# A change to a kernel

A Trainium2 kernel in Tile. Each change is traced through the code before it is run; then its result is given, and at the end why.

## The reference

~~~python
import jax, jax.numpy as jnp
from jax import lax
import numpy as np
D_MODEL = 1024
BATCH = 1
SEQ = 512
DEPTH = 1
N_RET_HEADS = 8
RET_HEAD_DIM = D_MODEL // N_RET_HEADS
RET_WIDTH = N_RET_HEADS * RET_HEAD_DIM
RET_CHUNK = 128
ROPE_BASE = 10000.0
CONV_WIDTH = D_MODEL
CONV_GROUPS = 8
CONV_K = 3
FFN_HIDDEN = -(-8 * D_MODEL // (3 * 256)) * 256
EPS = 1e-6
N_MOD = 6
IN_SPLITS = [RET_WIDTH, RET_WIDTH, RET_WIDTH, RET_WIDTH,
             CONV_WIDTH, CONV_WIDTH, CONV_WIDTH,
             D_MODEL, D_MODEL]
IN_COLS = sum(IN_SPLITS)
kernel_name = "hybrid_retention_shortconv_block"
def rmsnorm(x, g):
    xf = x.astype(jnp.float32)
    y = xf * lax.rsqrt(jnp.mean(xf * xf, axis=-1, keepdims=True) + EPS)
    return (y * g.astype(jnp.float32)).astype(x.dtype)
def head_layernorm(y):
    yf = y.astype(jnp.float32)
    mu = jnp.mean(yf, axis=-1, keepdims=True)
    var = jnp.mean((yf - mu) ** 2, axis=-1, keepdims=True)
    return ((yf - mu) * lax.rsqrt(var + EPS)).astype(y.dtype)
def modulate(h, shift, scale):
    return h * (1.0 + scale[:, None, :]) + shift[:, None, :]
def rope(t, cos, sin):
    t1, t2 = jnp.split(t, 2, axis=-1)
    out = jnp.concatenate([t1 * cos - t2 * sin, t1 * sin + t2 * cos], axis=-1)
    return out.astype(t.dtype)
def retention_chunkwise(q, k, v, log_gamma):
    B, S, H, d = q.shape
    N = S // RET_CHUNK
    def to_chunks(t):
        return t.reshape(B, N, RET_CHUNK, H, t.shape[-1]).transpose(0, 3, 1, 2, 4)
    qc, kc, vc = to_chunks(q), to_chunks(k), to_chunks(v)
    idx = jnp.arange(RET_CHUNK, dtype=jnp.float32)
    rel = idx[:, None] - idx[None, :]
    lg = log_gamma[:, None, None]
    dmask = jnp.where(rel >= 0, jnp.exp(lg * jnp.maximum(rel, 0.0)), 0.0)
    scores = jnp.einsum('bhncd,bhnmd->bhncm', qc, kc) * dmask[None, :, None]
    inner = jnp.einsum('bhncm,bhnme->bhnce', scores, vc)
    zeta = jnp.exp(log_gamma[:, None] * (RET_CHUNK - 1 - idx)[None, :])
    kv = jnp.einsum('bhncd,bhnce->bhnde', kc * zeta[None, :, None, :, None], vc)
    chunk_decay = jnp.exp(log_gamma * RET_CHUNK)[None, :, None, None]
    def step(R, kv_n):
        return R * chunk_decay + kv_n, R
    _, R_prev = lax.scan(step, jnp.zeros_like(kv[:, :, 0]), kv.transpose(2, 0, 1, 3, 4))
    R_prev = R_prev.transpose(1, 2, 0, 3, 4)
    xi = jnp.exp(log_gamma[:, None] * (idx + 1.0)[None, :])
    cross = jnp.einsum('bhncd,bhnde->bhnce', qc, R_prev) * xi[None, :, None, :, None]
    out = inner + cross
    return out.transpose(0, 2, 3, 1, 4).reshape(B, S, H, vc.shape[-1])
def setup_inputs(seed: int = 0) -> dict:
    key = jax.random.key(seed)
    ks = jax.random.split(key, 20)
    D = D_MODEL
    nrm = lambda k, shape, fan_in, s=1.0: s * jax.random.normal(k, shape, jnp.float32) * fan_in ** -0.5
    x = jax.random.normal(ks[0], (BATCH, SEQ, D), jnp.float32)
    c = jax.random.normal(ks[1], (BATCH, D), jnp.float32)
    positions = jnp.broadcast_to(jnp.arange(SEQ, dtype=jnp.int32)[None, :], (BATCH, SEQ))
    return {
        "x": x,
        "c": c,
        "positions": positions,
        "ada_w": nrm(ks[2], (DEPTH, D, N_MOD * D), D, 0.1),
        "ada_b": 0.02 * jax.random.normal(ks[3], (DEPTH, N_MOD * D), jnp.float32),
        "norm_mix_g": 1.0 + 0.02 * jax.random.normal(ks[4], (DEPTH, D), jnp.float32),
        "w_in": nrm(ks[5], (DEPTH, D, IN_COLS), D),
        "conv_w": nrm(ks[6], (DEPTH, CONV_K, CONV_WIDTH), CONV_K),
        "ret_w_out": nrm(ks[7], (DEPTH, RET_WIDTH, D), RET_WIDTH),
        "conv_w_out": nrm(ks[8], (DEPTH, CONV_WIDTH, D), CONV_WIDTH),
        "mix_w_out": nrm(ks[9], (DEPTH, D, D), D),
        "norm_ffn_g": 1.0 + 0.02 * jax.random.normal(ks[10], (DEPTH, D), jnp.float32),
        "ffn_w_gate": nrm(ks[11], (DEPTH, D, FFN_HIDDEN), D),
        "ffn_w_up": nrm(ks[12], (DEPTH, D, FFN_HIDDEN), D),
        "ffn_w_down": nrm(ks[13], (DEPTH, FFN_HIDDEN, D), FFN_HIDDEN),
        "final_norm_g": 1.0 + 0.02 * jax.random.normal(ks[14], (D,), jnp.float32),
    }
def reference(x, c, positions, ada_w, ada_b, norm_mix_g, w_in, conv_w, ret_w_out,
              conv_w_out, mix_w_out, norm_ffn_g, ffn_w_gate, ffn_w_up, ffn_w_down,
              final_norm_g):
    B, S, D = x.shape
    H, d = N_RET_HEADS, RET_HEAD_DIM
    log_gamma = jnp.log(1.0 - 2.0 ** (-5.0 - jnp.arange(H, dtype=jnp.float32)))
    inv_freq = 1.0 / (ROPE_BASE ** (jnp.arange(0, d, 2, dtype=jnp.float32) / d))
    ang = positions.astype(jnp.float32)[..., None] * inv_freq
    cos, sin = jnp.cos(ang)[:, :, None, :], jnp.sin(ang)[:, :, None, :]
    split_pts = list(np.cumsum(IN_SPLITS)[:-1])
    cs = jax.nn.silu(c)
    for l in range(DEPTH):
        mod = cs @ ada_w[l] + ada_b[l]
        sh_m, sc_m, gt_m, sh_f, sc_f, gt_f = jnp.split(mod, N_MOD, axis=-1)
        h = modulate(rmsnorm(x, norm_mix_g[l]), sh_m, sc_m)
        proj = h @ w_in[l]
        q, k, v, g_ret, b_cv, c_cv, u_cv, g_a, g_b = jnp.split(proj, split_pts, axis=-1)
        q = rope(q.reshape(B, S, H, d), cos, sin)
        k = rope(k.reshape(B, S, H, d), cos, sin) * (d ** -0.5)
        v = v.reshape(B, S, H, d)
        y_ret = head_layernorm(retention_chunkwise(q, k, v, log_gamma)).reshape(B, S, RET_WIDTH)
        y_a = (jax.nn.silu(g_ret) * y_ret) @ ret_w_out[l]
        u = c_cv * u_cv
        u_pad = jnp.pad(u, ((0, 0), (CONV_K - 1, 0), (0, 0)))
        w = conv_w[l]
        conv = u_pad[:, 0:S] * w[0]
        for tap in range(1, CONV_K):
            conv = conv + u_pad[:, tap:tap + S] * w[tap]
        y_b = (b_cv * conv) @ conv_w_out[l]
        merged = jax.nn.sigmoid(g_a) * y_a + jax.nn.sigmoid(g_b) * y_b
        x = x + gt_m[:, None, :] * (merged @ mix_w_out[l])
        h = modulate(rmsnorm(x, norm_ffn_g[l]), sh_f, sc_f)
        f = (jax.nn.silu(h @ ffn_w_gate[l]) * (h @ ffn_w_up[l])) @ ffn_w_down[l]
        x = x + gt_f[:, None, :] * f
    return rmsnorm(x, final_norm_g)
_drawn_inputs = setup_inputs
def setup_inputs(seed=0):
    import zlib
    import numpy as np
    out = dict(_drawn_inputs(seed))
    spreads = {}
    factors = {'ada_b': 3.287,
     'norm_mix_g': 8.0,
     'ret_w_out': 2.746,
     'norm_ffn_g': 64.0,
     'final_norm_g': 8.292}
    for name, (base, spread) in spreads.items():
        noise = np.random.default_rng([zlib.crc32(name.encode()), seed]).standard_normal(out[name].shape)
        drawn = base * np.exp(spread * noise) if base else spread * noise
        out[name] = __import__('jax').numpy.asarray(drawn.astype(out[name].dtype))
    for name, factor in factors.items():
        out[name] = (out[name] * factor).astype(out[name].dtype)
    return out
~~~

## The kernel

This version passes the check below.

~~~python
import math
from contextlib import ExitStack
import numpy as np
import concourse.bass as bass
import concourse.tile as tile
from concourse import mybir
from concourse.masks import make_identity
from concourse._compat import with_exitstack
F32 = mybir.dt.float32
F32R = mybir.dt.float32r
BF16 = mybir.dt.bfloat16
I32 = mybir.dt.int32
AF = mybir.ActivationFunctionType
ALU = mybir.AluOpType
AX = mybir.AxisListType
P = 128
S = 512
D = 1024
H = 8
KT = D // P
NT = S // P
FFN = 2816
NF = FFN // P
EPS = 1e-6
TWOPI = 2.0 * math.pi
MAGIC = 1.5 * 2.0**23
HALF = 0.4999999
COL = {n: i * D for i, n in enumerate(("q", "k", "v", "g", "b", "c", "u", "ga", "gb"))}
ADA = {n: i * D for i, n in enumerate(("sh_m", "sc_m", "gt_m", "sh_f", "sc_f", "gt_f"))}
def inv_two_pi_parts():
    from fractions import Fraction
    rest = Fraction("0.15915494309189533576888376337251436203445964574045644874766734405889679763")
    parts = []
    for _ in range(5):
        m, e = math.frexp(float(rest))
        p = math.ldexp(round(m * 4096), e - 12)
        parts.append(p)
        rest -= Fraction(p)
    return parts
class InTurn:
    def __init__(self, tc, engine):
        self.tc, self.engine, self.strict, self.last = tc, engine, False, None
    def __getattr__(self, name):
        op = getattr(self.engine, name)
        def run(*args, **kw):
            if self.strict and self.last is not None:
                with self.tc.issue_after(self.last.ins):
                    self.last = op(*args, **kw)
            else:
                self.last = op(*args, **kw)
            return self.last
        return run
@with_exitstack
def block_kernel(ctx, tc, x, c, positions, ada_w, ada_b, norm_mix_g, w_in, conv_w, ret_w_out,
                 conv_w_out, mix_w_out, norm_ffn_g, ffn_w_gate, ffn_w_up, ffn_w_down,
                 final_norm_g, inv_freq, decay, out):
    nc = tc.nc
    pe, vec, act, pool = (InTurn(tc, e) for e in (nc.tensor, nc.vector, nc.scalar, nc.gpsimd))
    mm, transpose = pe.matmul, pe.transpose
    cp = ctx.enter_context(tc.tile_pool(name="cp", bufs=1))
    hp = ctx.enter_context(tc.tile_pool(name="hp", bufs=1))
    wp = ctx.enter_context(tc.tile_pool(name="wp", bufs=4))
    tp = ctx.enter_context(tc.tile_pool(name="tp", bufs=32))
    sp = ctx.enter_context(tc.tile_pool(name="sp", bufs=4))
    ps = ctx.enter_context(tc.tile_pool(name="ps", bufs=4, space=bass.MemoryType.PSUM))
    def slot(name, dt=F32, shape=None):
        return tp.tile(shape or [P, S], dt, tag="slot", name=name)
    def scr(name, dt=F32, shape=None):
        return tp.tile(shape or [P, S], dt, tag="scr", bufs=12, name=name)
    def misc(name, dt=F32):
        return tp.tile([P, S], dt, tag="misc", bufs=6, name=name)
    def acc(name):
        return ps.tile([P, S], F32, tag="acc", bufs=4, name=name)
    def aux(name, shape=None):
        return ps.tile(shape or [P, S], F32, tag="aux", bufs=2, name=name)
    def pv(name):
        return ps.tile([P, S], F32, tag="pv", bufs=2, name=name)
    def load_raw(src, k0, nk, n0, nn, name):
        t = wp.tile([P, nk, nn], F32, tag="raw", bufs=3, name=name)
        with tc.issue_after(load_raw.last.ins):
            load_raw.last = nc.sync.dma_start(
                t, src[k0 * P:(k0 + nk) * P, n0:n0 + nn].rearrange("(k p) n -> p k n", p=P))
        return t
    def split(view, shape, name, eng=None):
        hi = wp.tile(shape, F32R, tag="hi", name=name + "_h")
        act.copy(hi, view)
        lo = wp.tile(shape, F32R, tag="lo", name=name + "_l")
        (eng or vec).tensor_tensor(lo, view, hi.bitcast(F32), ALU.subtract)
        return hi, lo
    def split_act(src, name, hi=None, lo=None, eng=None):
        hi = slot(name + "_h", F32R) if hi is None else hi
        lo = slot(name + "_l", F32R) if lo is None else lo
        act.copy(hi, src)
        (eng or vec).tensor_tensor(lo, src, hi.bitcast(F32), ALU.subtract)
        return hi, lo
    def mm3(o, wh, wl, xh, xl, first, last):
        mm(o, lhsT=wl, rhs=xh, start=first, stop=False)
        mm(o, lhsT=wh, rhs=xl, start=False, stop=False)
        mm(o, lhsT=wh, rhs=xh, start=False, stop=last)
    small = nc.gpsimd
    rows = cp.tile([P, P], F32, name="rows")
    vec.memset(rows, 0.0)
    R_ADA, R_GM, R_GF, R_CW = 0, 48, 56, 64
    small.dma_start(rows[0:48], ada_b.rearrange("o (r p) -> (o r) p", p=P))
    small.dma_start(rows[48:56], norm_mix_g.rearrange("o (r p) -> (o r) p", p=P))
    small.dma_start(rows[56:64], norm_ffn_g.rearrange("o (r p) -> (o r) p", p=P))
    small.dma_start(rows[64:88], conv_w.rearrange("o t (r p) -> (o t r) p", p=P))
    ident = cp.tile([P, P], F32, name="ident")
    make_identity(nc, ident)
    eps_t = cp.tile([P, 1], F32, name="eps_t")
    nc.gpsimd.memset(eps_t, EPS)
    ones32 = cp.tile([P, P], F32, name="ones32")
    nc.gpsimd.memset(ones32, 1.0)
    blk = cp.tile([P, P], F32, name="blk")
    nc.gpsimd.memset(blk, 0.0)
    nc.gpsimd.memset(blk[0:64, 0:64], 1.0)
    nc.gpsimd.memset(blk[64:128, 64:128], 1.0)
    HS = S // 2
    c_sb = cp.tile([P, KT], F32, name="c_sb")
    nc.sync.dma_start(c_sb, c.rearrange("o (p k) -> (o p) k", p=P))
    small = nc.gpsimd
    ivf = cp.tile([P, 1], F32, name="ivf")
    small.dma_start(ivf, inv_freq.rearrange("(f o) -> f o", o=1))
    posi = cp.tile([P, HS], I32, name="posi")
    for i in range(2):
        small.dma_start(posi[64 * i:64 * i + 64],
                        positions[0, HS * i:HS * (i + 1)].partition_broadcast(64))
    x2 = x[0].rearrange("(t p) (h n) -> t h p n", p=P, n=S)
    cs = cp.tile([P, KT], F32, name="cs")
    act.activation(cs, c_sb, AF.Silu)
    warm = cp.tile([P, 1], F32, name="warm")
    with tc.issue_after(act.last.ins):
        act.activation(warm, eps_t, AF.Sqrt)
    blkr = cp.tile([P, P], F32R, name="blkr")
    act.copy(blkr, blk)
    onesr = cp.tile([P, P], F32R, name="onesr")
    act.copy(onesr, ones32)
    vecs = []
    def rows_by_feature():
        tr = aux("tr_rows")
        transpose(tr[:, 0:P], rows, ident)
        vecs.append(cp.tile([P, P], F32, name="vecs"))
        act.copy(vecs[0], tr[:, 0:P])
    aw = ada_w[0].rearrange("(p k) n -> p k n", p=P)
    aw6 = ada_w[0].rearrange("(p k) (s n) -> p k s n", p=P, n=D)
    def ada_sum(pieces, n, name):
        a = sp.tile([P, n], F32, tag="adaacc", bufs=2, name=f"acc_{name}")
        for k, piece in enumerate(pieces):
            m = n // len(piece)
            for i, w in enumerate(piece):
                o = a[:, i * m:(i + 1) * m]
                if k == 0:
                    vec.tensor_scalar_mul(o, w, cs[:, 0:1])
                else:
                    vec.scalar_tensor_tensor(o, w, cs[:, k:k + 1], o, ALU.mult, ALU.add)
        return a
    mod = {}
    for f in ("m", "f"):
        mod["a_" + f] = cp.tile([P, KT], F32, name="a_" + f)
        mod["s_" + f] = cp.tile([P, KT], F32, name="s_" + f)
    ada_raw = {}
    ADA_PE = (0,)
    def ada_load(f, j, n):
        s0 = 0 if f == "m" else 3
        cols = slice(j * P, (j + n) * P)
        pieces = []
        if f == "m":
            raw = wp.tile([P, KT, 2, P], F32, tag="raw", bufs=3, name=f"ada_{f}{j}")
            for k in range(0, KT, 4):
                for i in range(2):
                    load_raw.last = nc.sync.dma_start(raw[:, k:k + 4, i],
                                                      aw6[:, k:k + 4, s0 + i, cols])
            pieces = [[raw[:, k].rearrange("p s n -> p (s n)")] for k in range(KT)]
        else:
            for k in range(0, KT, 4):
                raw = wp.tile([P, 4, 2, n * P], F32, tag="raw", bufs=3, name=f"ada_{f}{j}_{k}")
                for i in range(2):
                    load_raw.last = nc.sync.dma_start(raw[:, :, i], aw6[:, k:k + 4, s0 + i, cols])
                pieces += [[raw[:, q].rearrange("p s n -> p (s n)")] for q in range(4)]
        ada_raw[f, j] = pieces
    def mod_vecs(f, j, n):
        pieces = ada_raw.pop((f, j))
        pt = aux(f"mod_{f}{j}")
        if f == "m" and j in ADA_PE:
            for i in range(2):
                for k in range(KT):
                    mm(pt[:, i:i + 1], lhsT=pieces[k][0][:, i * P:(i + 1) * P], rhs=cs[:, k:k + 1],
                       start=k == 0, stop=k == KT - 1)
        else:
            a = ada_sum(pieces, 2 * n * P, f"{f}{j}")
            for i in range(2 * n):
                mm(pt[:, i:i + 1], lhsT=a[:, i * P:(i + 1) * P], rhs=ones32[:, 0:1],
                   start=True, stop=True)
        if not vecs:
            rows_by_feature()
        r0 = R_ADA + ADA["sc_" + f] // P + j
        r1 = R_ADA + ADA["sh_" + f] // P + j
        g0 = (R_GM if f == "m" else R_GF) + j
        av = mod["a_" + f][:, j:j + n]
        vec.tensor_tensor(av, pt[:, n:2 * n], vecs[0][:, r0:r0 + n], ALU.add)
        vec.scalar_tensor_tensor(av, av, 1.0, vecs[0][:, g0:g0 + n], ALU.add, ALU.mult)
        vec.tensor_tensor(mod["s_" + f][:, j:j + n], pt[:, 0:n], vecs[0][:, r1:r1 + n], ALU.add)
    def half_ss(part, s, h, name):
        junk = sp.tile([P, S], BF16, tag="junk", bufs=2, name=f"{name}_j{h}")
        act.activation(junk, part, AF.Square, accum_out=s[:, h:h + 1])
    def row_rstd(s, name):
        r = sp.tile([P, 1], F32, tag="rr", name=name + "_r")
        vec.tensor_tensor(r, s[:, 0:1], s[:, 1:2], ALU.add)
        act.activation(r, r, AF.Sqrt, scale=1.0 / D, bias=eps_t)
        vec.reciprocal(r, r)
        return r
    ang, angh, ah = misc("ang"), misc("angh", F32R), misc("ah")
    fr, fy, ft = misc("fr"), misc("fy"), misc("ft")
    ivp = inv_two_pi_parts()
    def to_frac(o, a, scale, n):
        pool.tensor_scalar(fy[:, 0:n], a, scale, MAGIC, ALU.mult, ALU.add)
        yield pool.tensor_scalar(fy[:, 0:n], fy[:, 0:n], 1.0, -MAGIC, ALU.mult, ALU.add)
        if scale != 1.0:
            pool.tensor_scalar(o, a, scale, 0.0, ALU.mult, ALU.add)
            a = o
        yield pool.tensor_tensor(o, a, fy[:, 0:n], ALU.subtract)
    def add_scaled(o, a, scale):
        pool.tensor_scalar(fy[:, 0:HS], a, scale, 0.0, ALU.mult, ALU.add)
        yield pool.tensor_tensor(o, o, fy[:, 0:HS], ALU.add)
    def rotary():
        pool.tensor_copy(ang[:, 0:HS], posi)
        yield pool.tensor_scalar(ang[:, 0:HS], ang[:, 0:HS], ivf, None, ALU.mult)
        act.copy(angh[:, 0:HS], ang[:, 0:HS])
        yield pool.tensor_copy(ah[:, 0:HS], angh[:, 0:HS].bitcast(F32))
        yield pool.tensor_tensor(ah[:, HS:S], ang[:, 0:HS], ah[:, 0:HS], ALU.subtract)
        f = fr[:, 0:HS]
        yield from to_frac(fr, ah, ivp[0], S)
        yield from to_frac(fr, fr, 1.0, S)
        yield from to_frac(ft, ah, ivp[1], S)
        yield pool.tensor_tensor(fr, fr, ft, ALU.add)
        yield from to_frac(ft[:, 0:HS], ah[:, 0:HS], ivp[2], HS)
        yield pool.tensor_tensor(f, f, ft[:, 0:HS], ALU.add)
        yield pool.tensor_tensor(f, f, fr[:, HS:S], ALU.add)
        yield from add_scaled(f, ah[:, HS:S], ivp[2])
        yield from add_scaled(f, ah[:, 0:HS], ivp[3])
        yield from add_scaled(f, ah[:, HS:S], ivp[3])
        yield from add_scaled(f, ah[:, 0:HS], ivp[4])
        yield from to_frac(f, f, 1.0, HS)
        yield pool.tensor_scalar(fr[:, HS:S], f, 1.0, 0.25, ALU.mult, ALU.add)
        yield from to_frac(fr[:, HS:S], fr[:, HS:S], 1.0, HS)
    rotary_steps = rotary()
    def rotary_on(n):
        for _ in range(n):
            if next(rotary_steps, None) is None:
                return
    wi = w_in[0]
    xs = [[None] * 2 for _ in range(NT)]
    w_raw = {}
    def x_load():
        for t in range(NT):
            xt = wp.tile([P, 2, S], F32, tag="hi", name=f"x_{t}")
            for h in range(2):
                xs[t][h] = xt[:, h]
                nc.sync.dma_start(xs[t][h], x2[t, h])
    def w_load(k):
        for n in "vkq":
            w_raw[n, k] = scr(f"w_{n}0_{k}", F32, [P, 2, 2 * P])
            load_raw.last = nc.sync.dma_start(
                w_raw[n, k], wi[k * P:(k + 2) * P, COL[n]:COL[n] + 2 * P].rearrange(
                    "(k p) n -> p k n", p=P))
    loads = [lambda: ada_load("m", 0, 1), x_load, lambda: w_load(0)]
    for k in range(1, KT):
        loads.append(lambda k=k: ada_load("m", k, 1))
        if k % 2 == 0:
            loads.append(lambda k=k: w_load(k))
    plan = [4, 6, 7, 9, 10, 12, 13, 13]
    pe.strict = pool.strict = True
    for fn in loads[:2]:
        fn()
    made = [2]
    ssq = sp.tile([P, NT, 2], F32, tag="ssq", bufs=1, name="ssq")
    r4 = sp.tile([P, NT], F32, tag="r4", bufs=1, name="r4")
    act.strict = vec.strict = True
    def x_squares(t):
        half_ss(xs[t][0], ssq[:, t], 0, f"n1_{t}")
        junk = sp.tile([P, S], BF16, tag="junk2", bufs=1, name=f"n1k_{t}")
        vec.scalar_tensor_tensor(junk, xs[t][1], 1.0, xs[t][1], ALU.mult, ALU.mult,
                                 accum_out=ssq[:, t, 1:2])
        vec.tensor_tensor(r4[:, t:t + 1], ssq[:, t, 0:1], ssq[:, t, 1:2], ALU.add)
    def x_sqrt(t):
        r = r4[:, t:t + 1]
        act.activation(r, r, AF.Sqrt, scale=1.0 / D, bias=eps_t)
    def x_scaled(t):
        r = r4[:, t:t + 1]
        vec.reciprocal(r, r)
        vec.tensor_scalar_mul(xs[t][0], xs[t][0], r)
    x_squares(0)
    x_squares(1)
    x_sqrt(0)
    x_scaled(0)
    x_squares(2)
    x_sqrt(1)
    x_scaled(1)
    x_squares(3)
    x_sqrt(2)
    x_sqrt(3)
    x_scaled(2)
    mod_vecs("m", 0, 1)
    x_scaled(3)
    rotary_on(1)
    Hh = hp.tile([P, KT, S], F32R, tag="Hh", name="Hh")
    Hl = hp.tile([P, KT, S], F32R, tag="Hl", name="Hl")
    grp = [("v", 0), ("v", 1), ("k", 0), ("k", 1), ("q", 0), ("q", 1)]
    gps = {}
    for i, g in enumerate(grp):
        gps[g] = acc(f"p_{g[0]}{g[1]}") if i < 4 else pv(f"p_{g[0]}{g[1]}")
    wt = {}
    hist = []
    PRE = (12, 4, 4, 4, 4, 4, 4, 4)
    W_POOL = [("q", 0)] + [(n, k) for k in (2, 4, 6) for n in "vkq"][:-2]
    ROT = (2, 3, 3, 3, 6, 7, 9)
    hlast = []
    def w_split(n, k):
        wt[n, k] = split_act(w_raw.pop((n, k)), "", slot(f"w_{n}0_{k}_h", F32R, [P, 2, 2 * P]),
                             slot(f"w_{n}0_{k}_l", F32R, [P, 2, 2 * P]),
                             pool if (n, k) in W_POOL else None)
    def ready(k):
        for fn in loads[made[0]:plan[k]]:
            fn()
        made[0] = max(made[0], plan[k])
        if k:
            mod_vecs("m", k, 1)
        if k == 0:
            for n in "vkq":
                w_split(n, k)
        tx = aux(f"tx_{k}")
        for t in range(NT):
            transpose(tx[:, t * P:(t + 1) * P],
                                xs[t][k // 4][:, (k % 4) * P:(k % 4 + 1) * P], ident)
        h32 = slot(f"h32_{k}")
        av, sv = mod["a_m"][:, k:k + 1], mod["s_m"][:, k:k + 1]
        act.activation(h32, tx, AF.Identity, scale=av, bias=sv)
        hist.append(act.copy(Hh[:, k, :], h32))
        hlast.append(vec.tensor_tensor(Hl[:, k, :], h32, Hh[:, k, :].bitcast(F32), ALU.subtract))
        if k % 2 and k + 1 < KT:
            for n in "vkq":
                w_split(n, k + 1)
    def products(k):
        ops = []
        for part in range(3):
            at = k == 0 and part == 0, k == KT - 1 and part == 2
            x = (Hl if part == 2 else Hh)[:, k, :]
            for n, i in grp:
                w = wt[n, k - k % 2][1 if part == 0 else 0][:, k % 2, :]
                if n == "v":
                    for t in range(2):
                        ts = slice((2 * i + t) * P, (2 * i + t + 1) * P)
                        ops.append((n, i, gps[n, i][:, 2 * t * P:2 * (t + 1) * P], x[:, ts], w,
                                    (at[0] and t == 0, at[1] and t == 1)))
                else:
                    ops.append((n, i, gps[n, i], w[:, i * P:(i + 1) * P], x, at))
        if k == KT - 1:
            ops.sort(key=lambda o: grp.index(o[:2]))
        return ops
    ready(0)
    act.strict = vec.strict = False
    with tc.issue_after(act.last.ins):
        rotary_on(2)
        for t in range(NT):
            act.mul(xs[t][1], xs[t][1], r4[:, t:t + 1])
    for k in range(KT):
        for i, (_, _, o, w, x, (first, last)) in enumerate(products(k)):
            if i == PRE[k] and k + 1 < KT:
                ready(k + 1)
                rotary_on(ROT[k])
            mm(o, lhsT=w, rhs=x, start=first, stop=last)
    rotary_on(100)
    pe.strict = pool.strict = False
    gate_w = {}
    def gate_split(p, i):
        if i == 0:
            gate_w[p] = load_raw(wi, 0, KT, COL["g"] + 2 * p * P, 2 * P, f"w_g{p}").rearrange(
                "p k (h e c) -> p k h e c", h=2, e=2)
        hi, lo = split(gate_w[p][:, :, :, i, :], [P, KT, 2, 64], f"w_g{p}{i}")
        gate_w[p, i] = [w.rearrange("p k h c -> p k (h c)") for w in (hi, lo)]
    with tc.issue_after(hist[-1].ins), tc.issue_after(hlast[-1].ins):
        for i in range(2):
            gate_split(0, i)
    with tc.issue_after(vec.last.ins):
        vec.tensor_scalar(fr, fr, HALF, -HALF, ALU.min, ALU.max)
    hist.append(act.last)
    later = []
    def after(n, fn):
        later.append([n, fn])
    def tick():
        due = [e for e in later if e[0] <= 1]
        later[:] = [[n - 1, fn] for n, fn in later if n > 1]
        for _, fn in due:
            fn()
    ropeC = cp.tile([P, S], F32, name="ropeC")
    ropeS = cp.tile([P, S], F32, name="ropeS")
    def rope_tables():
        for half in range(2):
            a0 = slice(half * 64, half * 64 + 64)
            for dup in range(2):
                o0 = slice(dup * 64, dup * 64 + 64)
                t0 = slice(half * HS, half * HS + HS)
                with tc.issue_after(hist[-1].ins):
                    act.activation(ropeC[o0, t0], fr[a0, HS:S], AF.Sin, scale=TWOPI)
                    act.activation(ropeS[o0, t0], fr[a0, 0:HS], AF.Sin,
                                   scale=TWOPI if dup == 0 else -TWOPI)
    def rope(pt, name):
        a = scr(name + "_a")
        b = scr(name + "_b")
        vec.tensor_tensor(a, pt, ropeC, ALU.mult)
        vec.tensor_tensor(b[0:64], pt[64:128], ropeS[64:128], ALU.mult)
        vec.tensor_tensor(b[64:128], pt[0:64], ropeS[0:64], ALU.mult)
        vec.tensor_tensor(a, a, b, ALU.add)
        return split_act(a, name)
    def value(pt, name, into, b):
        pt = pt.rearrange("p (q n) -> p q n", n=P)
        mean = sp.tile([P, NT], F32, tag="vm", name=name + "_m")
        vec.tensor_reduce(mean, pt, axis=AX.X, op=ALU.add)
        vec.tensor_scalar_mul(mean, mean, 1.0 / P)
        vc = scr(name + "_c", F32, [P, NT, P])
        vec.tensor_tensor(vc, pt, mean.unsqueeze(2).to_broadcast([P, NT, P]), ALU.subtract)
        into[b] = split_act(vc, name, slot(name + "_h", F32R, [P, NT, P]),
                            slot(name + "_l", F32R, [P, NT, P]))
    def value_proj(p, eng=None):
        raw = load_raw(wi, 0, KT, COL["v"] + 2 * p * P, 2 * P, f"w_v{p}")
        ws = [split(raw[:, 4 * s:4 * s + 4, :], [P, 4, 2 * P], f"w_v{p}{s}", eng) for s in range(2)]
        for b in range(2):
            pt = acc(f"p_v{p}{b}")
            for k in range(KT):
                wh, wl = (w[:, k % 4, :] for w in ws[k // 4])
                for t in range(2):
                    ts = slice((2 * b + t) * P, (2 * b + t + 1) * P)
                    o = pt[:, 2 * t * P:2 * (t + 1) * P]
                    mm(o, lhsT=Hl[:, k, ts], rhs=wh, start=k == 0 and t == 0, stop=False)
                    mm(o, lhsT=Hh[:, k, ts], rhs=wl, start=False, stop=False)
                    mm(o, lhsT=Hh[:, k, ts], rhs=wh, start=False, stop=k == KT - 1 and t == 1)
            yield b, pt
            tick()
    def fm_gemm(pt, wh, wl, Ah, Al, ts=slice(0, S)):
        for k in range(KT):
            xh, xl = (Ah[:, k, ts], Al[:, k, ts]) if Al is not None else Ah[k]
            kh, kl = (wh[k], wl[k]) if isinstance(wh, list) else (wh[:, k, :], wl[:, k, :])
            mm3(pt[:, ts], kh, kl, xh, xl, k == 0, k == KT - 1)
        return pt
    def proj(src, col, Ah, Al, name, eng=None):
        raw = load_raw(src, 0, KT, col, 2 * P, "w_" + name)
        for i in range(2):
            wh, wl = split(raw[:, :, i * P:(i + 1) * P], [P, KT, P], f"w_{name}{i}", eng)
            yield i, fm_gemm(acc(f"p_{name}{i}"), wh, wl, Ah, Al)
            tick()
    def gate_proj(p):
        for i in range(2):
            if p:
                gate_split(p, i)
            wh, wl = gate_w.pop((p, i))
            yield i, fm_gemm(acc(f"p_g{p}{i}"), wh, wl, Hh, Hl)
            tick()
    ret_in = [None] * H
    def retention(p, kk, qq, vv, gg):
        dec, ys, sm = {}, {}, {}
        yh = [scr(f"y{p}_{e}") for e in range(2)]
        sqs = {}
        def scores(u):
            i, j = divmod(u, NT)
            n = S - j * P
            if j == 0:
                dec[i] = misc(f"dec{2 * p + i}")
                with tc.issue_after(load_raw.last.ins):
                    nc.sync.dma_start(dec[i], decay[2 * p + i])
            st = aux(f"st{p}_{u}")
            mm3(st[:, 0:n], kk[i][0][:, j * P:(j + 1) * P], kk[i][1][:, j * P:(j + 1) * P],
                qq[i][0][:, j * P:], qq[i][1][:, j * P:], True, True)
            s32 = scr(f"sm{p}_{u}")
            vec.tensor_tensor(s32[:, 0:n], st[:, 0:n], dec[i][:, 0:n], ALU.mult)
            sh, sl = scr(f"sh{p}_{u}", F32R), scr(f"sl{p}_{u}", F32R)
            sm[u] = split_act(s32[:, 0:n], "", sh[:, 0:n], sl[:, 0:n])
        def values(u):
            i, j = divmod(u, NT)
            if j == 0:
                ys[i] = pv(f"y{p}{i}")
            vh, vl = (v[:, 2 * (j % 2) + i, :] for v in vv[j // 2])
            mm3(ys[i][:, j * P:], vh, vl, sm[u][0], sm[u][1], j == 0, j == NT - 1)
            if j == NT - 1:
                for e in range(2):
                    act.copy(yh[e][64 * i:64 * i + 64], ys[i][64 * e:64 * e + 64])
        def squares():
            sq = [scr(f"sq{p}{e}") for e in range(2)]
            for e in range(2):
                act.activation(sq[e], yh[e], AF.Square)
            vec.tensor_tensor(sq[0], sq[0], sq[1], ALU.add)
            sqs[0] = split_act(sq[0], "", scr(f"sq{p}_h", F32R), scr(f"sq{p}_l", F32R))
        rstd = [None]
        def variance():
            var = aux(f"var{p}")
            mm(var, lhsT=blkr, rhs=sqs[0][1], start=True, stop=False)
            mm(var, lhsT=blkr, rhs=sqs[0][0], start=False, stop=True)
            rstd[0] = scr(f"rstd{p}")
            act.activation(rstd[0], var, AF.Sqrt, scale=1.0 / P, bias=eps_t)
            vec.reciprocal(rstd[0], rstd[0])
            for e in range(2):
                yn = scr(f"yn{p}{e}")
                vec.tensor_tensor(yn, yh[e], gg[e], ALU.mult)
                vec.tensor_tensor(yn, yn, rstd[0], ALU.mult)
                ret_in[2 * p + e] = split_act(yn, f"ri{2 * p + e}")
        def step(u):
            if u < 8:
                scores(u)
            if u >= 1:
                values(u - 1)
        for u in range(9):
            after(2 + u, lambda u=u: step(u))
        after(11, squares)
        after(12, variance)
    for p in range(H // 2):
        kk, qq, vv, gg = {}, {}, {}, {}
        if p == 0:
            for i in range(2):
                value(gps["v", i], f"v{p}{i}", vv, i)
            rope_tables()
            for i in range(2):
                kk[i] = rope(gps["k", i], f"k{p}{i}")
            for i in range(2):
                qq[i] = rope(gps["q", i], f"q{p}{i}")
        else:
            for i, pt in value_proj(p, pool if p == 1 else None):
                value(pt, f"v{p}{i}", vv, i)
            for i, pt in proj(wi, COL["k"] + 2 * p * P, Hh, Hl, f"k{p}"):
                kk[i] = rope(pt, f"k{p}{i}")
            for i, pt in proj(wi, COL["q"] + 2 * p * P, Hh, Hl, f"q{p}"):
                qq[i] = rope(pt, f"q{p}{i}")
        retention(p, kk, qq, vv, gg)
        for i, pt in gate_proj(p):
            gg[i] = slot(f"g{p}{i}")
            act.activation(gg[i], pt, AF.Silu)
    conv_in = [None] * KT
    for p in range(KT // 2):
        cc, uu = {}, {}
        for i, pt in proj(wi, COL["c"] + 2 * p * P, Hh, Hl, f"c{p}"):
            cc[i] = scr(f"c{p}{i}")
            act.copy(cc[i], pt)
        for i, pt in proj(wi, COL["u"] + 2 * p * P, Hh, Hl, f"u{p}"):
            u = cc[i]
            vec.tensor_tensor(u, pt, cc[i], ALU.mult)
            f = 2 * p + i
            cw = [vecs[0][:, R_CW + 8 * t + f:R_CW + 8 * t + f + 1] for t in range(3)]
            cv = scr(f"cv{f}")
            vec.tensor_scalar_mul(cv, u, cw[2])
            vec.scalar_tensor_tensor(cv[:, 1:S], u[:, 0:S - 1], cw[1], cv[:, 1:S], ALU.mult,
                                     ALU.add)
            vec.scalar_tensor_tensor(cv[:, 2:S], u[:, 0:S - 2], cw[0], cv[:, 2:S], ALU.mult,
                                     ALU.add)
            uu[i] = cv
        for i, pt in proj(wi, COL["b"] + 2 * p * P, Hh, Hl, f"b{p}"):
            vec.tensor_tensor(uu[i], pt, uu[i], ALU.mult)
            conv_in[2 * p + i] = split_act(uu[i], f"ci{2 * p + i}")
    def ret_out(p):
        raw = wp.tile([P, KT, 2 * P], F32, tag="raw", bufs=3, name=f"w_ya{p}")
        src = ret_w_out[0, :, 2 * p * P:2 * (p + 1) * P].rearrange(
            "(q h e c) n -> h e c q n", h=2, e=2, c=64)
        dst = raw.rearrange("p (q e) n -> p e q n", e=2)
        for h in range(2):
            for e in range(2):
                load_raw.last = nc.sync.dma_start(dst[64 * h:64 * h + 64, e], src[h, e])
        for i in range(2):
            wh, wl = split(raw[:, :, i * P:(i + 1) * P], [P, KT, P], f"w_ya{p}{i}")
            yield i, fm_gemm(acc(f"p_ya{p}{i}"), wh, wl, ret_in, None)
            tick()
    m_a = [None] * KT
    merged = [None] * KT
    for p in range(KT // 2):
        sg = {}
        for i, pt in proj(wi, COL["ga"] + 2 * p * P, Hh, Hl, f"ga{p}"):
            sg[i] = scr(f"sga{p}{i}")
            act.activation(sg[i], pt, AF.Sigmoid)
        for i, pt in ret_out(p):
            vec.tensor_tensor(sg[i], pt, sg[i], ALU.mult)
            m_a[2 * p + i] = sg[i]
        ada_load("f", 2 * p, 2)
        mod_vecs("f", 2 * p, 2)
    gate = {}
    def gate_vec(name):
        gate[name] = [misc(f"{name}_{h}") for h in range(2)]
        for h in range(2):
            with tc.issue_after(load_raw.last.ins):
                nc.sync.dma_start(
                    gate[name][h],
                    ada_b[0, ADA[name] + h * S:ADA[name] + (h + 1) * S].partition_broadcast(P))
        for j in range(4):
            raw = wp.tile([P, KT, 2 * P], F32, tag="raw", bufs=3, name=f"ada_{name}{j}")
            col = ADA[name] + 2 * j * P
            load_raw.last = nc.sync.dma_start(raw, aw[:, :, col:col + 2 * P])
            a = ada_sum([[raw[:, k]] for k in range(KT)], 2 * P, f"{name}{j}")
            gh = sp.tile([P, 2 * P], F32R, tag="gh", bufs=1, name=f"gh_{name}{j}")
            gl = sp.tile([P, 2 * P], F32R, tag="gl", bufs=1, name=f"gl_{name}{j}")
            act.copy(gh, a)
            vec.tensor_tensor(gl, a, gh.bitcast(F32), ALU.subtract)
            pt = aux(f"gp_{name}{j}")
            mm(pt[:, 0:2 * P], lhsT=onesr, rhs=gl, start=True, stop=False)
            mm(pt[:, 0:2 * P], lhsT=onesr, rhs=gh, start=False, stop=True)
            gv = gate[name][j // 2][:, (j % 2) * 2 * P:(j % 2 + 1) * 2 * P]
            vec.tensor_tensor(gv, gv, pt[:, 0:2 * P], ALU.add)
    for p in range(KT // 2):
        sg = {}
        for i, pt in proj(wi, COL["gb"] + 2 * p * P, Hh, Hl, f"gb{p}"):
            sg[i] = scr(f"sgb{p}{i}")
            act.activation(sg[i], pt, AF.Sigmoid)
        for i, pt in proj(conv_w_out[0], 2 * p * P, conv_in, None, f"yb{p}"):
            f = 2 * p + i
            vec.tensor_tensor(sg[i], pt, sg[i], ALU.mult)
            vec.tensor_tensor(sg[i], sg[i], m_a[f], ALU.add)
            merged[f] = split_act(sg[i], f"mg{f}")
        if p == 1:
            gate_vec("gt_m")
    def tm_gemm(src, acts, k0, nk, h, groups, early, name):
        ws = []
        for kc in range(0, nk, 4):
            m = min(4, nk - kc)
            raw = load_raw(src, k0 + kc, m, h * S, S, f"w_{name}{h}_{kc}")
            for s in range(0, m, 2):
                ws.append(split(raw[:, s:s + 2, :], [P, 2, S], f"w_{name}{h}_{kc + s}"))
        def one(k, t):
            wh, wl = ws[k // 2][0][:, k % 2, :], ws[k // 2][1][:, k % 2, :]
            ah, al = acts[k]
            ts = slice(t * P, (t + 1) * P)
            mm(groups[t], lhsT=al[:, ts], rhs=wh, start=k == 0, stop=False)
            mm(groups[t], lhsT=ah[:, ts], rhs=wl, start=False, stop=False)
            mm(groups[t], lhsT=ah[:, ts], rhs=wh, start=False, stop=k == nk - 1)
        for k in range(early):
            for t in range(NT):
                one(k, t)
        for t in range(NT):
            for k in range(early, nk):
                one(k, t)
            yield t
    x1 = [[slot(f"x1_{t}_{h}") for h in range(2)] for t in range(NT)]
    with tc.issue_after(load_raw.last.ins):
        for t in range(NT):
            for h in range(2):
                nc.sync.dma_start(x1[t][h], x2[t, h])
    def add_gated(t, h, pt, g):
        d = scr(f"dx_{g}{t}{h}")
        vec.tensor_tensor(d, pt, gate[g][h], ALU.mult)
        vec.tensor_tensor(x1[t][h], x1[t][h], d, ALU.add)
    Gh = hp.tile([P, KT, S], F32R, tag="Hh", name="Gh")
    Gl = hp.tile([P, KT, S], F32R, tag="Hl", name="Gl")
    ss2 = [sp.tile([P, 2], F32, tag="ss", name=f"n2s_{t}") for t in range(NT)]
    def norm2(t):
        r = row_rstd(ss2[t], f"n2_{t}")
        xn = []
        for h in range(2):
            xn.append(scr(f"xn2_{t}{h}"))
            vec.tensor_scalar_mul(xn[h], x1[t][h], r)
        def rest():
            ts = slice(t * P, (t + 1) * P)
            for h in range(2):
                tx = aux(f"tx2_{t}{h}", [P, 4, P])
                for k in range(4):
                    nc.tensor.transpose(tx[:, k, :], xn[h][:, k * P:(k + 1) * P], ident)
                ks = slice(4 * h, 4 * h + 4)
                h32 = scr(f"h232_{t}{h}", F32, [P, 4, P])
                for k in range(4):
                    q = slice(4 * h + k, 4 * h + k + 1)
                    if k % 2:
                        act.activation(h32[:, k, :], tx[:, k, :], AF.Identity,
                                       scale=mod["a_f"][:, q], bias=mod["s_f"][:, q])
                    else:
                        vec.tensor_scalar(h32[:, k, :], tx[:, k, :], mod["a_f"][:, q],
                                          mod["s_f"][:, q], ALU.mult, ALU.add)
                act.copy(Gh[:, ks, ts], h32)
                vec.tensor_tensor(Gl[:, ks, ts], h32, Gh[:, ks, ts].bitcast(F32), ALU.subtract)
        after(1, rest)
    early_w = []
    raw = load_raw(ffn_w_gate[0], 0, KT, 0, 2 * P, "w_fg0")
    for i in range(2):
        wh, wl = [], []
        for k in range(0, KT, 4):
            h, l = split_act(raw[:, k:k + 4, i * P:(i + 1) * P], "",
                             slot(f"w_fg0{i}_{k}h", F32R, [P, 4, P]),
                             slot(f"w_fg0{i}_{k}l", F32R, [P, 4, P]))
            wh += [h[:, q, :] for q in range(4)]
            wl += [l[:, q, :] for q in range(4)]
        early_w.append((wh, wl))
    for h in range(2):
        groups = [acc(f"mix{h}_{t}") for t in range(NT)]
        for t in tm_gemm(mix_w_out[0], merged, 0, KT, h, groups, 4 if h == 0 else 0, "mix"):
            tick()
            add_gated(t, h, groups[t], "gt_m")
            half_ss(x1[t][h], ss2[t], h, f"n2_{t}")
            if h == 1:
                norm2(t)
    def first_ffn():
        ws, pts = list(early_w), [acc(f"p_fg0{i}") for i in range(2)]
        raw = load_raw(ffn_w_up[0], 0, KT, 0, 2 * P, "w_fu0")
        for i in range(2):
            ws.append(split(raw[:, :, i * P:(i + 1) * P], [P, KT, P], f"w_fu0{i}", pool))
            pts.append(acc(f"p_fu0{i}"))
        for half in range(2):
            for i in range(4):
                fm_gemm(pts[i], ws[i][0], ws[i][1], Gh, Gl, slice(half * HS, half * HS + HS))
                if half == 0 and i == 0:
                    tick()
                if half == 1 and i >= 2:
                    yield i - 2, pts[i - 2], pts[i]
    def swiglu(col):
        if col == 0:
            for i, pg, pu in first_ffn():
                g = scr(f"fg{col}_{i}")
                act.activation(g, pg, AF.Silu)
                vec.tensor_tensor(g, pu, g, ALU.mult)
                yield split_act(g, f"fa{i}")
            return
        gg = {}
        for i, pt in proj(ffn_w_gate[0], col, Gh, Gl, f"fg{col}"):
            gg[i] = scr(f"fg{col}_{i}")
            act.activation(gg[i], pt, AF.Silu)
        for i, pt in proj(ffn_w_up[0], col, Gh, Gl, f"fu{col}"):
            vec.tensor_tensor(gg[i], pt, gg[i], ALU.mult)
            yield split_act(gg[i], f"fa{col}_{i}")
    o2 = out[0].rearrange("(t p) (h n) -> t h p n", p=P, n=S)
    ss3 = [sp.tile([P, 2], F32, tag="ss", name=f"nfs_{t}") for t in range(NT)]
    PARTS = ((0, 12), (12, 10))
    for part, (f0, nf) in enumerate(PARTS):
        af = []
        for q in range(nf // 2):
            af += swiglu((f0 + 2 * q) * P)
        if part == 0:
            gate_vec("gt_f")
        for h in range(2):
            groups = [acc(f"dn{part}{h}_{t}") for t in range(NT)]
            if part == 1 and h == 0:
                fg = [misc(f"fg_{i}") for i in range(2)]
                for i in range(2):
                    with tc.issue_after(load_raw.last.ins):
                        nc.sync.dma_start(
                            fg[i], final_norm_g[i * S:(i + 1) * S].partition_broadcast(P))
            for t in tm_gemm(ffn_w_down[0], af, f0, nf, h, groups, nf - (6 if part and h else 4),
                             f"dn{part}"):
                add_gated(t, h, groups[t], "gt_f")
                if part == 1:
                    half_ss(x1[t][h], ss3[t], h, f"nf_{t}")
                    vec.tensor_tensor(x1[t][h], x1[t][h], fg[h], ALU.mult)
                if part == 1 and h == 1:
                    r = row_rstd(ss3[t], f"nf_{t}")
                    for i in range(2):
                        o = scr(f"o_{t}{i}")
                        if i:
                            vec.tensor_scalar_mul(o, x1[t][i], r)
                        else:
                            act.mul(o, x1[t][i], r)
                        nc.sync.dma_start(o2[t, i], o)
_INS = ["x", "c", "positions", "ada_w", "ada_b", "norm_mix_g", "w_in", "conv_w", "ret_w_out",
        "conv_w_out", "mix_w_out", "norm_ffn_g", "ffn_w_gate", "ffn_w_up", "ffn_w_down",
        "final_norm_g"]
def shape_constants():
    e = np.arange(0, P, 2, dtype=np.float32) / np.float32(P)
    inv_freq = np.float32(1) / np.power(10000.0, e.astype(np.float64)).astype(np.float32)
    lg = np.log(1.0 - 2.0 ** (-5.0 - np.arange(H))).astype(np.float32).astype(np.float64)
    rel = np.arange(S)[None, :] - np.arange(P)[:, None]
    dec = np.exp(lg[:, None, None] * np.maximum(rel, 0)[None]) * (rel >= 0)[None] * P**-0.5
    return np.tile(inv_freq, 2), dec.astype(np.float32)
def kernel(**inputs):
    import concourse.bacc as bacc
    from concourse.bass_utils import run_bass_kernel_spmd
    nc = bacc.Bacc("TRN2", target_bir_lowering=False, num_devices=1)
    arrays, args = {}, []
    given = {n: np.ascontiguousarray(inputs[n]) for n in _INS}
    given["inv_freq"], given["decay"] = shape_constants()
    for name, a in given.items():
        arrays[f"in_{name}_dram"] = a
        args.append(nc.dram_tensor(f"in_{name}_dram", a.shape, mybir.dt.from_np(a.dtype),
                                   kind="ExternalInput").ap())
    args.append(nc.dram_tensor("out_0_dram", (1, S, D), F32, kind="ExternalOutput").ap())
    with tile.TileContext(nc) as tc:
        block_kernel(tc, *args)
    r = run_bass_kernel_spmd(nc, [arrays], core_ids=[0])
    return r.results[0]["out_0_dram"]
~~~

## The check

Each version is built for the chip and then run in the instruction-level simulator with its race detector on. The run must end, and the outputs must be finite and agree with the reference within bounds. A version can fail by a data race, a semaphore race, a deadlock, NaN or inf, wrong values, a read of memory that it has not written, or a refusal by the build. The simulator fills memory that was never written with NaN and refuses most reads of bytes that still belong to an earlier tile. Tile gives a tile its slot at its first write; tiles of one tag take their slots in the order in which the code first writes them, while other ready work may be reordered; a deadlock over slots is found when the kernel is built. The race detector takes semaphore waits and drains, with what follows from them, as order. Queue order serves between TensorE's matmuls and transposes, except in the row-tile case below; on another engine it does not order a compute instruction's write after an earlier compute instruction's read, whatever the distance. It also counts as data races, when nothing orders them, two engines on one PSUM bank and 32-partition quadrant, reads included; two matmuls from different row tiles of one tiling mode into one bank and quadrant; and two Pool instructions in which different Q7 cores both read or both write the same 16 partitions, the cores being counted from each operand's start partition. A wait on an engine's compute instruction covers its earlier compute instructions. Most reads of SBUF or PSUM bytes last written under another tensor's name are refused, padding included.

## Change 1, to the kernel above

~~~diff
--- before.py
+++ after.py
@@ -202,7 +202,7 @@
         vec.tensor_tensor(mod["s_" + f][:, j:j + n], pt[:, 0:n], vecs[0][:, r1:r1 + n], ALU.add)
     def half_ss(part, s, h, name):
         junk = sp.tile([P, S], BF16, tag="junk", bufs=2, name=f"{name}_j{h}")
-        act.activation(junk, part, AF.Square, accum_out=s[:, h:h + 1])
+        act.activation(junk[:, 0:part.shape[-1]], part, AF.Square, accum_out=s[:, h:h + 1])
     def row_rstd(s, name):
         r = sp.tile([P, 1], F32, tag="rr", name=name + "_r")
         vec.tensor_tensor(r, s[:, 0:1], s[:, 1:2], ALU.add)
@@ -611,36 +611,41 @@
             merged[f] = split_act(sg[i], f"mg{f}")
         if p == 1:
             gate_vec("gt_m")
-    def tm_gemm(src, acts, k0, nk, h, groups, early, name):
+    def tm_gemm(src, acts, k0, nk, h, groups, early, name, cut=False):
         ws = []
         for kc in range(0, nk, 4):
             m = min(4, nk - kc)
             raw = load_raw(src, k0 + kc, m, h * S, S, f"w_{name}{h}_{kc}")
             for s in range(0, m, 2):
                 ws.append(split(raw[:, s:s + 2, :], [P, 2, S], f"w_{name}{h}_{kc + s}"))
-        def one(k, t):
-            wh, wl = ws[k // 2][0][:, k % 2, :], ws[k // 2][1][:, k % 2, :]
+        parts = [(t, slice(0, S)) for t in range(NT)]
+        if cut:
+            parts[-1:] = [(NT - 1, slice(i * HS, (i + 1) * HS)) for i in range(2)]
+        def one(k, i):
+            t, cs = parts[i]
+            wh, wl = ws[k // 2][0][:, k % 2, cs], ws[k // 2][1][:, k % 2, cs]
             ah, al = acts[k]
             ts = slice(t * P, (t + 1) * P)
-            mm(groups[t], lhsT=al[:, ts], rhs=wh, start=k == 0, stop=False)
-            mm(groups[t], lhsT=ah[:, ts], rhs=wl, start=False, stop=False)
-            mm(groups[t], lhsT=ah[:, ts], rhs=wh, start=False, stop=k == nk - 1)
+            o = groups[i][:, cs]
+            mm(o, lhsT=al[:, ts], rhs=wh, start=k == 0, stop=False)
+            mm(o, lhsT=ah[:, ts], rhs=wl, start=False, stop=False)
+            mm(o, lhsT=ah[:, ts], rhs=wh, start=False, stop=k == nk - 1)
         for k in range(early):
-            for t in range(NT):
-                one(k, t)
-        for t in range(NT):
+            for i in range(len(parts)):
+                one(k, i)
+        for i, part in enumerate(parts):
             for k in range(early, nk):
-                one(k, t)
-            yield t
+                one(k, i)
+            yield part if cut else part[0]
     x1 = [[slot(f"x1_{t}_{h}") for h in range(2)] for t in range(NT)]
     with tc.issue_after(load_raw.last.ins):
         for t in range(NT):
             for h in range(2):
                 nc.sync.dma_start(x1[t][h], x2[t, h])
-    def add_gated(t, h, pt, g):
-        d = scr(f"dx_{g}{t}{h}")
-        vec.tensor_tensor(d, pt, gate[g][h], ALU.mult)
-        vec.tensor_tensor(x1[t][h], x1[t][h], d, ALU.add)
+    def add_gated(t, h, pt, g, cs=slice(0, S)):
+        d = scr(f"dx_{g}{t}{h}_{cs.start}")[:, cs]
+        vec.tensor_tensor(d, pt[:, cs], gate[g][h][:, cs], ALU.mult)
+        vec.tensor_tensor(x1[t][h][:, cs], x1[t][h][:, cs], d, ALU.add)
     Gh = hp.tile([P, KT, S], F32R, tag="Hh", name="Gh")
     Gl = hp.tile([P, KT, S], F32R, tag="Hl", name="Gl")
     ss2 = [sp.tile([P, 2], F32, tag="ss", name=f"n2s_{t}") for t in range(NT)]
@@ -717,7 +722,7 @@
             vec.tensor_tensor(gg[i], pt, gg[i], ALU.mult)
             yield split_act(gg[i], f"fa{col}_{i}")
     o2 = out[0].rearrange("(t p) (h n) -> t h p n", p=P, n=S)
-    ss3 = [sp.tile([P, 2], F32, tag="ss", name=f"nfs_{t}") for t in range(NT)]
+    ss3 = [sp.tile([P, 3], F32, tag="ss3", name=f"nfs_{t}") for t in range(NT)]
     PARTS = ((0, 12), (12, 10))
     for part, (f0, nf) in enumerate(PARTS):
         af = []
@@ -733,21 +738,33 @@
                     with tc.issue_after(load_raw.last.ins):
                         nc.sync.dma_start(
                             fg[i], final_norm_g[i * S:(i + 1) * S].partition_broadcast(P))
-            for t in tm_gemm(ffn_w_down[0], af, f0, nf, h, groups, nf - (6 if part and h else 4),
-                             f"dn{part}"):
-                add_gated(t, h, groups[t], "gt_f")
-                if part == 1:
-                    half_ss(x1[t][h], ss3[t], h, f"nf_{t}")
-                    vec.tensor_tensor(x1[t][h], x1[t][h], fg[h], ALU.mult)
-                if part == 1 and h == 1:
-                    r = row_rstd(ss3[t], f"nf_{t}")
-                    for i in range(2):
-                        o = scr(f"o_{t}{i}")
-                        if i:
-                            vec.tensor_scalar_mul(o, x1[t][i], r)
-                        else:
-                            act.mul(o, x1[t][i], r)
-                        nc.sync.dma_start(o2[t, i], o)
+            if part == 0 or h == 0:
+                for t in tm_gemm(ffn_w_down[0], af, f0, nf, h, groups, nf - 4, f"dn{part}"):
+                    add_gated(t, h, groups[t], "gt_f")
+                    if part == 1:
+                        half_ss(x1[t][h], ss3[t], h, f"nf_{t}")
+                        vec.tensor_tensor(x1[t][h], x1[t][h], fg[h], ALU.mult)
+                continue
+            groups.append(aux("dn_last"))
+            xg = {}
+            for t, cs in tm_gemm(ffn_w_down[0], af, f0, nf, h, groups, nf - 6, f"dn{part}", True):
+                add_gated(t, h, groups[NT if cs.start else t], "gt_f", cs)
+                half_ss(x1[t][h][:, cs], ss3[t], 1 + cs.start // HS, f"nf_{t}")
+                if cs.start == 0:
+                    xg[t] = scr(f"xg_{t}")
+                else:
+                    vec.tensor_tensor(ss3[t][:, 0:1], ss3[t][:, 0:1], ss3[t][:, 1:2], ALU.add)
+                vec.tensor_tensor(xg[t][:, cs], x1[t][h][:, cs], fg[h][:, cs], ALU.mult)
+                if cs.stop < S:
+                    continue
+                r = row_rstd(ss3[t][:, cs.start // HS:], f"nf_{t}")
+                for i in (1, 0):
+                    o = scr(f"o_{t}{i}")
+                    if i:
+                        vec.tensor_scalar_mul(o, xg[t], r)
+                    else:
+                        act.mul(o, x1[t][0], r)
+                    nc.sync.dma_start(o2[t, i], o)
 _INS = ["x", "c", "positions", "ada_w", "ada_b", "norm_mix_g", "w_in", "conv_w", "ret_w_out",
         "conv_w_out", "mix_w_out", "norm_ffn_g", "ffn_w_gate", "ffn_w_up", "ffn_w_down",
         "final_norm_g"]
~~~

### Trace

**Step 1, hunks in order.**
- `half_ss`: the `junk` output becomes `junk[:, 0:part.shape[-1]]`. Tag `junk` is kept.
- `tm_gemm`: gains `cut`. `parts` lists (t, column slice), `groups` is indexed by part, and the yield becomes `part if cut else part[0]`.
- `add_gated`: gains `cs`, which slices `d`, `pt`, `gate` and `x1`. It uses one `scr` slot per call.
- `ss3`: width 2 becomes 3, and the tag `ss` becomes `ss3` (pool `sp`, 4 slots).
- Final loop: the three cases other than part 1, h 1 keep the old body without the output. Part 1, h 1 adds an `aux` bank `dn_last`, tiles `xg` in `scr`, partial sums in `ss3` columns 1 and 2, and the output.

**Step 2, `half_ss` widths.** Do the older callers still get the same instruction? `xs[t][0]` is `xt[:, h]` of a `[P, 2, S]` tile, so its last extent is 512, and `x1[t][h]` is also 512. The cut calls pass 256 columns, so input and output are both 256 wide. Nothing reads `junk`. The operands are SBUF, which ScalarE may read and write.

**Step 3, `tm_gemm` uncut.** `parts` is (0..3, 0:512), so `one(k, i)` has t = i and `groups[i][:, 0:512]`. The yield is `part[0]`, an integer, as the mix loop and the first three down loops unpack. These matmuls match the old ones.

**Step 4, `tm_gemm` cut.** `parts[-1:]` replaces the last entry with (3, 0:256) and (3, 256:512), giving five parts.
- With nk = 10 and early = 4, k = 0..3 covers parts 0..4, then each part runs k = 4..9.
- For part 4, `wh` is `ws[k // 2][0][:, k % 2, 256:512]` and the output is `groups[4][:, 256:512]`, 256 columns by 256.
- Can one half's `start` clear the other half's bits? Part 3 writes acc bank `groups[3]` and part 4 writes `dn_last`, two live tiles and so two banks. Each has one `start` at k = 0 and one `stop` at k = 9. The zero regions do not meet.
- Can VectorE read `groups[3]` while TensorE writes part 4? They are different banks, so no collision arises.

**Step 5, slots and deadlock.**
- PSUM holds acc 4 + aux 2 + pv 2 = 8 banks, unchanged. The earlier `aux` users, the last being `gp_gt_f3`, have their readers already issued, so `dn_last` gets a slot.
- The weight tags `hi` and `lo` have 4 slots for 5 splits. The fifth waits for `ws[0]`, whose readers are k = 0 and 1 in the early loop. Those need only `ws[0]`, so nothing circles.
- `scr` has 12 slots. For t = 3 the first writes go `dx` low, `xg_3`, `dx` high, `o_31`, `o_30`. `xg_3` stays live across one `dx`, and at most a handful are live together. Each `o` frees after its DMA. No cycle.

**Step 6, SBUF total.** The room is small enough to add up, per partition.
- tp: 50 × 2048 = 102400. hp: 32768. wp: 3 × 8192 + 8 × 4096 = 57344. Sum 192512.
- sp large tiles: 4096 + 2048 + 1024 + 1024 + 1024 = 9216, giving 201728.
- cp large tiles: 7 × 512 + 1024 + 4096 = 8704, giving 210432.
- Small tiles at 32 B each: cp 9 × 32 = 288; sp 14 × 32 = 448. Sum 211168.
- The new `ss3` tag adds 4 × 32 = 128, giving 211296 against about 208 KiB. A 128 B granule would already have put the passing code above that limit, so the 32 B granule stands. It fits.

**Step 7, name rebinding.** `for t, cs in tm_gemm(...)` rebinds `cs`, the silu tile that `ada_sum` and `mod_vecs` capture. Does either run afterwards? The last such call is `gate_vec("gt_f")` in part 0, while the rebinding occurs at part 1, h 1, the last loop of the kernel. Inside `add_gated` and `one`, `cs` is local. This closes.

**Step 8, written bytes.** `xg[t]` for t = 0..2 is written over 0:512 at once. `xg[3]` is written 0:256 and then 256:512 before `vec.tensor_scalar_mul(o, xg[t], r)`. Each `d` is read only in the columns it wrote. `x1[t][0]` was scaled by `fg[0]` at h = 0, and `x1[t][1]` is now left unscaled, its scaled copy being `xg`. `gate` and `fg` are fully loaded. No unwritten byte is read.

**Step 9, sums for t = 0..2.** At h = 0, `half_ss(..., ss3[t], h)` writes column 0. At h = 1, cs = 0:512 and `1 + 0 // 256` = 1, so column 1 gets the second half's sum. `cs.stop < S` is false, and `row_rstd(ss3[t][:, 0:])` adds columns 0 and 1. This is the full row of 1024, right.

**Step 10, sums for t = 3.** Let A be the sum over features 0:512, B over 512:768 and C over 768:1024.
- Column 0 = A from h = 0.
- First cut part, start 0: column 1 = B, `xg[3]` is created, its low half written, then `continue`.
- Second cut part, start 256: `1 + 256 // 256` = 2, so column 2 = C. The else branch runs `vec.tensor_tensor(ss3[t][:, 0:1], ss3[t][:, 0:1], ss3[t][:, 1:2], ALU.add)`. Its first operand is the destination, so column 0 = A + B, and column 1 stays B.
- Then `row_rstd(ss3[t][:, cs.start // HS:], ...)` passes `ss3[t][:, 1:]`. Inside, `s[:, 0:1]` is column 1 and `s[:, 1:2]` is column 2.

Does the sum contain A? `vec.tensor_tensor(r, s[:, 0:1], s[:, 1:2], ALU.add)` gives B + C. Column 0, the only place that holds A, is not read.

**Step 11, size of the error.** `scale=1.0 / D` still divides by 1024. B + C covers 512 of 1024 features of similar magnitude, so the mean square is about half its true value and r is about 1.41 times too large. Both `o_30` and `o_31` use that r, so rows 384 to 511 of the output, a quarter of it, come out roughly 40 percent too large. They remain finite, because B + C is positive and columns 1 and 2 are written.

**Step 12, order.** The new writes and reads of `ss3`, `xg` and `x1` are all tile accesses, so dependencies across ScalarE and VectorE are tracked, including ScalarE's column 2 before the VectorE add in `row_rstd`. The output DMAs write disjoint `o2[t, i]`. No manual semaphore appears.

**Step 13, weighing.** Build, space, slots, banks and order all close. The row statistic for the last token tile omits the first 512 features on every schedule. The forecast is a run that ends with finite outputs whose last 128 rows miss the reference by far more than a rounding difference.

Verdict before the run: it gives wrong values (chance of passing: 3 in 100).

### Result

The version gave wrong values.

~~~text
output 0 (1, 512, 1024): relative error 2.139e-01 (under 2e-2 is asked for); farthest at (0, 389, 396): 96.96394348144531 for 62.92458724975586
~~~

## Trying a fix

Step 10 found it: `row_rstd` gets B + C, since A + B was stored in column 0, outside its view. Row 389 lies in that token tile; 96.96 over 62.92 is 1.54, near step 11's 1.41, and 0.41 over a quarter of the rows gives about 0.21, the printed 2.139e-01.

~~~diff
--- before.py
+++ after.py
@@ -754,5 +754,5 @@
                     xg[t] = scr(f"xg_{t}")
                 else:
-                    vec.tensor_tensor(ss3[t][:, 0:1], ss3[t][:, 0:1], ss3[t][:, 1:2], ALU.add)
+                    vec.tensor_tensor(ss3[t][:, 1:2], ss3[t][:, 0:1], ss3[t][:, 1:2], ALU.add)
                 vec.tensor_tensor(xg[t][:, cs], x1[t][h][:, cs], fg[h][:, cs], ALU.mult)
                 if cs.stop < S:
~~~

With the destination moved to column 1, that column holds A + B and column 2 holds C, so `row_rstd` over `ss3[t][:, 1:]` sums all 1024 features. Tiles 0 to 2 never take this branch. The add overwrites its own second input element for element, as other adds here do, and column 1 has no other later reader. No tile, slot or byte is added, and the earlier run already ended without a race, so little risk remains. Chance of passing: 97 in 100.

The patched version passed the check.

The run confirms that the outputs now agree with the reference within the bound; the patched version was not run on a chip. The patch cures the fault by giving the fold another destination. It adds no instruction and keeps the split tile, the `dn_last` bank and the output order. The try's numbers hold, 1.54 against step 11's 1.41 being one uneven row.

## Why change 1 failed

The deciding rule is plain dataflow in the code: a partial sum must land in a column that the reader takes. Before the change each tile had two sums, `half_ss` wrote them to columns 0 and 1, and `row_rstd` took `ss3[t]` whole, so nothing could fall outside its view. A chip would compute the same wrong sum, by the code's arithmetic (not run).

The trace in hindsight. The forecast before the first run was right, and by the real cause: step 10 decided it, with step 11 for the size. The recounted totals stand: 50 × 2048 = 102400, 210432 before the small tiles, 211296 with `ss3`, below about 208 KiB; five parts; five splits on four slots. Step 6 inferred the 32 B granule from the earlier kernel having fitted. The completed runs settle the doubts of steps 5 and 6 over slots and space, and the pass of the patched version bears out steps 4 and 12, for which no race was reported.

To carry over. When a reduction is split into more partial sums and folded in place, follow one item of the split case through each column: the column the fold writes must be among those the final slice passes on.
